# A change to a kernel

A Trainium2 kernel in Tile. Each change is traced through the code before it is run; then its result is given, and at the end why.

## The inputs

From the reference program:

~~~python
D_MODEL = 2048
BATCH = 1
SEQ = 256
DEPTH = 2
D_A = D_MODEL // 2
A_HEAD = 128
A_HEADS = D_A // A_HEAD
A_CHUNK = 128
D_B = D_MODEL // 2
B_GROUPS = 4
B_GROUP = D_B // B_GROUPS
B_WINDOWS = (2, 4, 8, 16)
D_C = D_MODEL
C_HEAD = 128
C_HEADS = D_C // C_HEAD
C_CHUNK = 64
D_FF = 5632
CONV_W = 3
N_EVEN = (DEPTH + 1) // 2
N_ODD = DEPTH // 2
ALPHA = (2 * DEPTH) ** 0.25
BETA = (8 * DEPTH) ** -0.25
LN_EPS = 1e-5
kernel_name = 'hybrid_gmlp_pool_hgrn2_convffn_deepnorm'
_first_inputs = setup_inputs
_narrow_inputs = setup_inputs
~~~

The reference program's inputs, by name, type and shape:

~~~text
x: float32 [1, 256, 2048]
ev_w_in: float32 [1, 2048, 3072]
ev_ln_v_g: float32 [1, 1024]
ev_ln_v_b: float32 [1, 1024]
ev_w_s: float32 [1, 8, 128, 128]
ev_b_s: float32 [1, 8, 128]
ev_w_pool: float32 [1, 4, 256, 256]
ev_pool_scale: float32 [1, 1024]
ev_w_out: float32 [1, 2048, 2048]
od_w_in: float32 [1, 2048, 8192]
od_norm_g: float32 [1, 2048]
od_w_out: float32 [1, 2048, 2048]
lb_param: float32 [2, 2048]
ffn_w_up: float32 [2, 2048, 11264]
ffn_conv_w: float32 [2, 3, 11264]
ffn_conv_b: float32 [2, 11264]
ffn_w_down: float32 [2, 5632, 2048]
ln1_g: float32 [2, 2048]
ln1_b: float32 [2, 2048]
ln2_g: float32 [2, 2048]
ln2_b: float32 [2, 2048]
~~~

## The kernel

This version passes the check below. Parts that the changes do not touch are left out, as marked.

~~~python
from contextlib import ExitStack
import numpy as np
import concourse.bass as bass
import concourse.tile as tile
from concourse import mybir
from concourse._compat import with_exitstack
F32 = mybir.dt.float32
F32R = mybir.dt.float32r
BF16 = mybir.dt.bfloat16
U8 = mybir.dt.uint8
AF = mybir.ActivationFunctionType
ALU = mybir.AluOpType
AX = mybir.AxisListType
PSUM = bass.MemoryType.PSUM
P = 128
S = 256
D = 2048
DFF = 5632
NF = DFF // P
EPS = 1e-5
ALPHA = float(np.float32(4.0 ** 0.25))
WIN = (2, 4, 8, 16)
SKEW = 3
UNIT_R = ("P1", "s", "P7", "s", "P3", "P2", "P6", "o", "P5", "o", "P4", "s", "s")
UNIT = ("P1", "s", "P2", "s", "P3", "o", "P7", "o", "P6", "o", "P5", "o", "P4", "s", "s")
BUFS = 3
EDGE = 244
class Weights:
    def __init__(self, nc, raw, hl, ahead):
        self.nc, self.raw, self.hl, self.ahead = nc, raw, hl, ahead
        self.feeds, self.loads = [], ([], [])
        self.n_load = [0, 0]
        self.phase = self.open = 0
        self.n_cast = self.n_take = self.n_prep = 0
        self.ring = {}
        self.done = {}
        self.on_pool = set()
    def _load(self, ap, tag):
        r = {"ap": ap, "tag": tag, "last": None, "tile": None, "then": None, "phase": self.phase}
        self.loads[tag != "w"].append(r)
        return r
    def _feed(self, r, uses=(), prep=None, after=None):
        n = len(self.feeds)
        for u in (r, *uses):
            u["last"] = n
        self.feeds.append({"r": r, "prep": prep, "after": after})
    def std(self, aps):
        for ap in aps:
            self._feed(self._load(ap, "w"))
    def quad(self, aps, rest, others=()):
        nc = self.nc
        r12, r11, r22, r21 = (self._load(aps[i], f"q{i}") for i in (3, 0, 2, 1))
        rest, others = iter(rest), iter(others)
        def flat(r):
            return r["tile"].rearrange("p k n -> p (k n)")
        def t3():
            nc.gpsimd.dma_start(flat(r12), flat(r22), accum_op=ALU.add)
        def t2():
            nc.vector.tensor_tensor(out=r11["tile"], in0=r11["tile"], in1=r12["tile"], op=ALU.add)
            nc.gpsimd.dma_start(flat(r21), flat(r11), accum_op=ALU.add)
        def t1():
            nc.vector.tensor_tensor(out=r22["tile"], in0=r11["tile"], in1=r22["tile"], op=ALU.subtract)
        r22["then"] = t3
        products = {"P1": (r11,), "P2": (r21,), "P3": (r22,), "P7": (r12,), "P6": (r11, (r12, r21), t2),
                    "P5": (r22, (r11,), t1), "P4": (r21, (r11,))}
        for f in UNIT:
            if f in products:
                self._feed(*products[f])
            else:
                ap = next(rest if f == "s" else others, None)
                if ap is not None:
                    self.std([ap])
    def chain(self, aps, rest, others=()):
        nc = self.nc
        a, b = self._load(aps[3], "qa"), self._load(aps[2], "qb")
        rest, others = iter(rest), iter(others)
        def add(ap):
            nc.gpsimd.dma_start(a["tile"].rearrange("p k n -> p (k n)"), ap, accum_op=ALU.add)
        def t1():
            nc.vector.tensor_tensor(out=b["tile"], in0=a["tile"], in1=b["tile"], op=ALU.subtract)
            add(aps[1])
        a["then"] = lambda: add(aps[2])
        products = {"P7": (a, (), None, lambda: add(aps[0])), "P3": (b,), "P6": (a, (b,), None, t1),
                    "P5": (b,), "P4": (a,)}
        plain = {"P1": aps[0], "P2": aps[1]}
        for f in UNIT_R:
            if f in products:
                self._feed(*products[f])
            else:
                ap = plain[f] if f in plain else next(rest if f == "s" else others, None)
                if ap is not None:
                    self.std([ap])
    def load(self, pieces=1, between=None, kind=0):
        r = self.loads[kind][self.n_load[kind]]
        tag = r["tag"]
        r["tile"] = w = self.raw[kind].tile([P, 4, 512], F32, name=f"w{kind}_{self.n_load[kind]}", tag=tag)
        n = 4 // pieces
        for k in range(0, 4, n):
            if between is not None:
                between(k)
            self.nc.sync.dma_start(w[:, k:k + n].rearrange("p k n -> p (k n)"),
                                   r["ap"][:, k * 512:(k + n) * 512])
        if r["then"]:
            r["then"]()
        self.ring.setdefault(tag, []).append(r)
        self.n_load[kind] += 1
    def room(self, kind):
        if kind not in self.raw or self.n_load[kind] == len(self.loads[kind]):
            return False
        r = self.loads[kind][self.n_load[kind]]
        if kind and r["phase"] != self.open:
            return False
        tag = r["tag"]
        ring = self.ring.get(tag, [])
        n = 1 if kind else BUFS
        return len(ring) < n or ring[-n]["last"] < self.n_cast
    def prep(self, upto):
        while self.n_prep < min(len(self.feeds), upto):
            p = self.feeds[self.n_prep]["prep"]
            if p:
                p()
            self.n_prep += 1
    def cast(self, pieces=1, between=None):
        i = self.n_cast
        w = self.feeds[i]["r"]["tile"]
        h = self.hl.tile([P, 4, 512], F32R, name=f"wh{i}", tag="wh")
        l = self.hl.tile([P, 4, 512], F32R, name=f"wl{i}", tag="wl")
        if i in self.on_pool:
            pieces, eng = 4, self.nc.gpsimd
        else:
            eng = self.nc.vector
        n = 4 // pieces
        self.prep(i + 1)
        for k in range(0, 4, n):
            if between is not None:
                between(k)
            sl = slice(k, k + n)
            self.nc.scalar.activation(h[:, sl], w[:, sl], AF.Copy)
            if k == 0:
                self.prep(i + 2)
            eng.tensor_tensor(out=l[:, sl], in0=w[:, sl], in1=h[:, sl].bitcast(F32), op=ALU.subtract)
        self.done[i] = (h, l)
        self.n_cast += 1
        if self.feeds[i]["after"]:
            self.feeds[i]["after"]()
    def more(self):
        for kind in (1, 0):
            while self.room(kind):
                self.load(kind=kind)
    def take(self):
        i = self.n_take
        self.more()
        while self.n_cast < min(len(self.feeds), i + 1 + self.ahead):
            self.cast()
            self.more()
        self.n_take += 1
        return self.done.pop(i)
@with_exitstack
def block_kernel(ctx: ExitStack, tc: tile.TileContext, a, out):
    nc = tc.nc
    V, A, G, T = nc.vector, nc.scalar, nc.gpsimd, nc.tensor
    const = ctx.enter_context(tc.tile_pool(name="const", bufs=1))
    small = ctx.enter_context(tc.tile_pool(name="small", bufs=2))
    edge = ctx.enter_context(tc.tile_pool(name="edge", bufs=1))
    resid = ctx.enter_context(tc.tile_pool(name="resid", bufs=1))
    acts = ctx.enter_context(tc.tile_pool(name="acts", bufs=1))
    gbp = ctx.enter_context(tc.tile_pool(name="gbp", bufs=1))
    raw = {0: ctx.enter_context(tc.tile_pool(name="raw", bufs=BUFS))}
    hl = ctx.enter_context(tc.tile_pool(name="hl", bufs=3))
    dram = ctx.enter_context(tc.tile_pool(name="dram", bufs=1, space=bass.MemoryType.DRAM))
    acc = ctx.enter_context(tc.tile_pool(name="acc", bufs=1, space=PSUM))
    banks = ["ps0", "ps1", "ps2", "ps3"]
    aux = ctx.enter_context(tc.tile_pool(name="aux", bufs=4, space=PSUM))
    W = Weights(nc, raw, hl, 2)
# ... lines 175 to 177 left out
        W.std([a["w_ev_out"][c, g] for g in (2, 3, 0, 1)])
    def plan_ffn(l):
        W.on_pool |= {len(W.feeds) + i for i in range(2)}
        up, down = a["w_up"][l], a["w_down"][l]
        W.phase += 1
        for p in range(11):
            if p == 0:
                W.std([up[0, g] for g in range(4)])
                W.std([up[11, g] for g in range(4)])
                continue
            now = [down[c, p - 1] for c in range(4 if p < 10 else 2)]
            W.quad([up[p, 0], up[p, 1], up[11 + p, 1], up[11 + p, 0]],
                   [up[p, 2], up[p, 3], up[11 + p, 2], up[11 + p, 3]], now)
        W.std([down[c, 9] for c in (2, 3)])
        W.std([down[c, 10] for c in range(4)])
    plan_ffn(0)
    W.on_pool |= {len(W.feeds) + i for i in range(2)}
    W.phase += 1
    wi, wo = a["w_od_in"], a["w_od_out"]
    for hg in range(4):
        n_out = 2 if hg < 3 else 1
        for u, (c1, c2) in enumerate(((4 + hg, 12 + hg), (hg, 8 + hg))):
            if hg == 0 and u == 0:
                W.std([wi[c, g] for c in (c1, c2) for g in range(4)])
            else:
                outs = [wo[c, hg - 1] for c in range(u * n_out, (u + 1) * n_out)] if hg else []
                W.chain([wi[c1, 0], wi[c1, 1], wi[c2, 1], wi[c2, 0]],
                        [wi[c1, 2], wi[c1, 3], wi[c2, 2], wi[c2, 3]], outs)
    W.std([wo[c, 2] for c in (2, 3)])
    W.std([wo[c, 3] for c in range(4)])
    plan_ffn(1)
    edge.tile([P, EDGE], F32, name="edge")
    cst = const.tile([P, 3, P], F32, name="cst")
    ident, tri, aft = (cst[:, i] for i in range(3))
    mhalf = const.tile([P, 4], F32, name="mhalf")
    G.memset(mhalf, -0.5)
    def new_T(kind, g, pool=acts):
        h = pool.tile([P, 4, S], F32R, name=f"{kind}h{g}", tag=f"{kind}h{g}")
        l = pool.tile([P, 4, S], F32R, name=f"{kind}l{g}", tag=f"{kind}l{g}")
        return h, l
    def split(dst, src, hs, scale=None):
        h, l = dst[0][hs], dst[1][hs]
        if scale is None:
            A.activation(h, src, AF.Copy)
            V.tensor_tensor(out=l, in0=src, in1=h.bitcast(F32), op=ALU.subtract)
        else:
            A.activation(h, src, AF.Copy, scale=scale)
            V.scalar_tensor_tensor(out=l, in0=src, scalar=scale, in1=h.bitcast(F32),
                                   op0=ALU.mult, op1=ALU.subtract)
    XT = [new_T("x", g) for g in range(4)]
    with tc.tile_pool(name="xload", bufs=2) as xl:
        wz = xl.tile([P, 512], BF16, name="wz")
        V.memset(wz, 0.0)
        pz = aux.tile([P, 512], F32, name="pz", tag="aux")
        for _ in range(10):
            T.matmul(pz, wz[:, 0:P], wz, start=True, stop=True)
        xr = [xl.tile([P, 4, S], F32, name="xr", bufs=4) for _ in range(4)]
        def xload(g, ks):
            nc.sync.dma_start(xr[g][:, ks], a["xT"][g].rearrange("p (k s) -> p k s", k=4)[:, ks])
        W.load(4, lambda k: xload(0, np.s_[k:k + 1]))
        for g in range(1, 4):
            xload(g, np.s_[0:4])
            W.load(4)
        W.cast(4, lambda k: split(XT[0], xr[0][:, k], np.s_[:, k]))
        split(XT[1], xr[1], np.s_[:, :, :])
        W.cast(4)
        for g in (2, 3):
            split(XT[g], xr[g], np.s_[:, :, :])
            W.cast(4)
    x_t = [resid.tile([P, D], F32, name=f"x{t}", tag=f"x{t}") for t in range(2)]
    waiting = []
    def later(n, fn):
        waiting.append([n, fn])
    def tick(n=1):
        due = []
        for w in waiting:
            w[0] -= n
        while True:
            due = [w for w in waiting if w[0] <= 0]
            if not due:
                return
            for w in due:
                waiting.remove(w)
                w[1]()
    def chunk(Ts, n, after, head=False, tail=False):
        ps = [acc.tile([P, 512], F32, name="ps", tag=b) for b in banks[:2]]
        banks[:] = banks[2:] + banks[:2]
        def mm(gi, w, t, ks=range(4)):
            h, l = w
            xh, xl_ = Ts[gi]
            ts = slice(t * P, (t + 1) * P)
            for k in ks:
                for i, (s, m) in enumerate(((xh, h), (xh, l), (xl_, h))):
                    T.matmul(ps[t], s[:, k, ts], m[:, k],
                             start=(gi == 0 and k == 0 and i == 0),
                             stop=(gi == n - 1 and k == 3 and i == 2))
        order = list(range(n))
        first = order[:SKEW] if head else []
        last = order[-SKEW:] if tail else []
        ws = [W.take() for _ in first]
        for t in range(2):
            for gi, w in zip(first, ws):
                mm(gi, w, t)
        for gi in order[len(first):n - len(last)]:
            if gi == n - 1:
                tick(9)
            w = W.take()
            for ks in ((0, 1), (2, 3)):
                for t in range(2):
                    mm(gi, w, t, ks)
                tick(0.5)
        if tail:
            tick(9)
        ws = [W.take() for _ in last]
        for t in range(2):
            for gi, w in zip(last, ws):
                mm(gi, w, t)
            after(t, ps[t])
    def combine(Ts, a21, a11, s3, o):
        sh = gbp.tile([P, 4, 4, P], F32R, name="sh", tag="g")
        sl = gbp.tile([P, 4, 4, P], F32R, name="sl", tag="b")
        t0, t1 = np.s_[:, :, 0:P], np.s_[:, :, P:S]
        def whole(f, g, ts):
            V.tensor_tensor(out=f, in0=Ts[g][0][ts].bitcast(F32), in1=Ts[g][1][ts].bitcast(F32), op=ALU.add)
        def put(i, f):
            split((sh[:, i], sl[:, i]), f, np.s_[:, :, :])
        whole(a21, 0, t1)
        whole(a11, 0, t0)
        V.tensor_tensor(out=s3, in0=a11, in1=a21, op=ALU.add)
        put(2, s3)
        whole(o, 1, t1)
        V.tensor_tensor(out=a21, in0=a21, in1=o, op=ALU.subtract)
        put(0, a21)
        V.scalar_tensor_tensor(out=a11, in0=a21, scalar=-1.0, in1=a11, op0=ALU.mult, op1=ALU.subtract)
        put(1, a11)
        whole(o, 1, t0)
        V.tensor_tensor(out=o, in0=o, in1=a11, op=ALU.add)
        put(3, o)
        return [(sh[:, i], sl[:, i]) for i in range(4)]
    def strassen(Ts, Ss, tile_of, done, others=(), unit=UNIT):
        bx, b11, b12, b21 = (acc.tile([P, 512], F32, name="ps", tag=b) for b in banks)
        banks[:] = [banks[i] for i in (1, 3, 0, 2)]
        started = set()
        def mm(bank_, w, sta, ts):
            for k in range(4):
                for i, (x, m) in enumerate(((sta[0], w[0]), (sta[0], w[1]), (sta[1], w[0]))):
                    T.matmul(bank_, x[:, k, ts], m[:, k], start=(id(bank_) not in started),
                             stop=(k == 3 and i == 2), skip_group_check=True)
                    started.add(id(bank_))
                if k == 1:
                    tick(0.25)
            tick(0.25)
        t0, t1, al = slice(0, P), slice(P, S), slice(0, P)
        r = {}
        def snap(name, tag=None):
            r[name] = tile_of(name, tag)
            A.activation(r[name], bx, AF.Copy)
        def p1():
            mm(bx, W.take(), Ts[0], t0)
            snap("p1")
        def p2():
            mm(b11, W.take(), Ts[1], t0)
        def p3():
            mm(b12, W.take(), Ss[3], al)
        def p7():
            mm(bx, W.take(), Ss[2], al)
            snap("p17", "p17")
            V.tensor_tensor(out=r["p17"], in0=r["p17"], in1=r["p1"], op=ALU.subtract)
        def p6():
            mm(bx, W.take(), Ss[1], al)
            snap("u3")
        def p5():
            mm(bx, W.take(), Ss[0], al)
            snap("z")
            V.tensor_tensor(out=r["p1"], in0=r["p1"], in1=b11, op=ALU.add)
            V.tensor_tensor(out=r["z"], in0=r["p17"], in1=r["z"], op=ALU.subtract)
        def p4():
            mm(b21, W.take(), Ts[1], t1)
            V.tensor_tensor(out=r["u3"], in0=b21, in1=r["u3"], op=ALU.subtract)
            done(0, [r["p1"], r["u3"]])
        def plain(g, c):
            w = W.take()
            for b, ts in (((b11, t0), (b21, t1)) if c == 0 else ((b12, t0), (bx, t1))):
                mm(b, w, Ts[g], ts)
        products = {"P1": p1, "P2": p2, "P3": p3, "P7": p7, "P6": p6, "P5": p5, "P4": p4}
        groups, others = iter(((2, 0), (3, 0), (2, 1), (3, 1))), iter(others)
# ... lines 364 to 379 left out
    def bank(mms):
        prev = None
        for i, (o, l, r) in enumerate(mms):
            ins = T.matmul(o, l, r, start=(i == 0), stop=(i == len(mms) - 1))
            if prev is not None:
                tc.add_manual_dep(ins.ins, prev.ins.name,
                                  mybir.DependencyInfo(mybir.DependencyClass.NoSync, mybir.DependencyReason.DATA),
                                  reason="one PSUM bank")
            prev = ins
    def transpose(dst, src):
        T.transpose(dst, src, ident)
    def rsqrt(dst, src, n, scale=None):
        if scale is None:
            V.tensor_scalar(out=dst, in0=src, scalar1=EPS, scalar2=None, op0=ALU.add)
        else:
            V.tensor_scalar(out=dst, in0=src, scalar1=scale, scalar2=EPS, op0=ALU.mult, op1=ALU.add)
        G.tensor_tensor(out=dst, in0=dst, in1=mhalf[:, 0:n], op=ALU.pow)
    def moments(st):
        mv = small.tile([P, 2], F32, name="mv")
        V.bn_aggr(mv, st)
        rs = small.tile([P, 1], F32, name="rs")
        rsqrt(rs, mv[:, 1:2], 1)
        return mv[:, 0:1], rs
    def normalize(dst, src, mean, rs, g, b):
        V.scalar_tensor_tensor(out=dst, in0=src, scalar=mean, in1=g, op0=ALU.subtract, op1=ALU.mult)
        V.scalar_tensor_tensor(out=dst, in0=dst, scalar=rs, in1=b, op0=ALU.mult, op1=ALU.add)
    def transpose_split(dst, src, t):
        pt = aux.tile([P, 4, P], F32, name="pt", tag="aux")
        for k in range(4):
            transpose(pt[:, k], src[:, k * P:(k + 1) * P])
        split(dst, pt, np.s_[:, :, t * P:(t + 1) * P])
    def load_gb(g_ap, b_ap, n=D, eng=G):
        g = gbp.tile([P, D], F32, name="g", tag="g")
        b = gbp.tile([P, D], F32, name="b", tag="b")
        eng.dma_start(g[:, 0:n], g_ap.rearrange("(o n) -> o n", o=1).broadcast_to([P, n]))
        eng.dma_start(b[:, 0:n], b_ap.rearrange("(o n) -> o n", o=1).broadcast_to([P, n]))
        return g, b
    def out_proj(Ts_by_chunk, n, scale_first, g_ap=None, b_ap=None, order=None, final=False):
        last = g_ap is not None
        if last:
            gt, bt = load_gb(g_ap, b_ap)
            sts = [small.tile([P, 4, 6], F32, name=f"st{t}") for t in range(2)]
            new = [new_T("x", g) for g in range(4)] if not final else None
        for c in range(4):
            cs = slice(c * 512, (c + 1) * 512)
            def after(t, ps):
                xs = x_t[t][:, cs]
                if scale_first:
                    V.scalar_tensor_tensor(out=xs, in0=xs, scalar=ALPHA, in1=ps, op0=ALU.mult, op1=ALU.add)
                else:
                    V.tensor_tensor(out=xs, in0=xs, in1=ps, op=ALU.add)
                if not last:
                    return
                V.bn_stats(sts[t][:, c], xs)
                if c < 3:
                    return
                mean, rs = moments(sts[t])
                for q in range(4):
                    qs = slice(q * 512, (q + 1) * 512)
                    normalize(x_t[t][:, qs], x_t[t][:, qs], mean, rs, gt[:, qs], bt[:, qs])
                    if final:
                        nc.sync.dma_start(out[t * P:(t + 1) * P, qs], x_t[t][:, qs])
                    else:
                        transpose_split(new[q], x_t[t][:, qs], t)
            chunk(Ts_by_chunk, n, after, tail=(last and c == 3))
        return new if last else None
    def product(ps, w, sta, t):
        for k in range(4):
            for i, (x, m) in enumerate(((sta[0], w[0]), (sta[0], w[1]), (sta[1], w[0]))):
                T.matmul(ps, x[:, k, t * P:(t + 1) * P], m[:, k], start=(k == 0 and i == 0),
                         stop=(k == 3 and i == 2))
    def add_x(t, c, ps, scale):
        xs = x_t[t][:, c * 512:(c + 1) * 512]
        if scale:
            V.scalar_tensor_tensor(out=xs, in0=xs, scalar=ALPHA, in1=ps, op0=ALU.mult, op1=ALU.add)
        else:
            V.tensor_tensor(out=xs, in0=xs, in1=ps, op=ALU.add)
        return xs
    def down(c, Ts, scale):
        w = W.take()
        for t in range(2):
            ps = aux.tile([P, 512], F32, name="pd", tag="aux")
            product(ps, w, Ts, t)
            tick(0.5)
            add_x(t, c, ps, scale)
    def last_down(get, g_ap, b_ap, final):
        gt, bt = load_gb(g_ap, b_ap)
        sts = [small.tile([P, 4, 6], F32, name=f"st{t}") for t in range(2)]
        new = [new_T("x", g) for g in range(4)] if not final else None
        pool_of = {}
        def out_bank(t, c):
            if t == 0 or c == 0:
                b = banks.pop(0)
                banks.append(b)
                return acc.tile([P, 512], F32, name="ps", tag=b)
            return aux.tile([P, 512], F32, name="pd", tag="aux")
        def after(t, c, ps):
            V.bn_stats(sts[t][:, c], add_x(t, c, ps, False))
        def norm(t):
            mean, rs = moments(sts[t])
            for q in range(4):
                qs = slice(q * 512, (q + 1) * 512)
                normalize(x_t[t][:, qs], x_t[t][:, qs], mean, rs, gt[:, qs], bt[:, qs])
                if final:
                    nc.sync.dma_start(out[t * P:(t + 1) * P, qs], x_t[t][:, qs])
                else:
                    transpose_split(new[q], x_t[t][:, qs], t)
        tick(9)
        Ts = get()
        w = W.take()
        for t in range(2):
            ps = out_bank(t, 0)
            product(ps, w, Ts, t)
            after(t, 0, ps)
        ws = [W.take() for _ in range(3)]
        for t in range(2):
            for c, w in zip((1, 2, 3), ws):
                ps = out_bank(t, c)
                product(ps, w, Ts, t)
                after(t, c, ps)
            norm(t)
        return new
    lb_d = dram.tile([16, P], F32, name="lb_d")
    def lower_bound():
        lp = small.tile([P, 2, 16], F32, name="lp", bufs=1)
        nc.sync.dma_start(lp, a["lbT"].rearrange("p (l h) -> p l h", l=2))
        mx = small.tile([P, 16], F32, name="mx", bufs=1)
        V.tensor_tensor(out=mx, in0=lp[:, 0], in1=lp[:, 1], op=ALU.max)
        for l in range(2):
            V.tensor_tensor(out=lp[:, l], in0=lp[:, l], in1=mx, op=ALU.subtract)
        A.activation(lp, lp, AF.Exp)
        V.tensor_tensor(out=mx, in0=lp[:, 0], in1=lp[:, 1], op=ALU.add)
        V.reciprocal(mx, mx)
        for l in range(2):
            V.tensor_tensor(out=lp[:, l], in0=lp[:, l], in1=mx, op=ALU.mult)
        V.tensor_tensor(out=lp[:, 1], in0=lp[:, 0], in1=lp[:, 1], op=ALU.add)
        V.tensor_tensor(out=lp[:, 1], in0=lp[:, 1], in1=lp[:, 0], op=ALU.subtract)
        def store():
            pl = aux.tile([16, P], F32, name="pl", tag="aux")
            transpose(pl, lp[:, 1])
            row = small.tile([16, P], F32, name="row", bufs=1)
            A.activation(row, pl, AF.Copy)
            nc.sync.dma_start(lb_d, row)
        later(1, store)
    ymix = ExitStack()
    yp = ymix.enter_context(tc.tile_pool(name="ymix0", bufs=1))
    YT = [new_T("y", g, yp) for g in range(4)]
    with tc.tile_pool(name="work0", bufs=1) as wk:
        v_t = [wk.tile([P, 1024], F32, name=f"v{t}") for t in range(2)]
        b_t = [wk.tile([P, 1024], F32, name=f"xb{t}") for t in range(2)]
        ws = wk.tile([P, 8, P], F32, name="ws")
        bs = wk.tile([P, 8], F32, name="bs")
        psc = wk.tile([P, 8], F32, name="psc")
        band = wk.tile([P, 4, 384], F32, name="band")
        def loads0():
            gb = load_gb(a["ln_v_g"], a["ln_v_b"], 1024, nc.sync)
            nc.sync.dma_start(ws, a["w_sT"].rearrange("p (h t) -> p h t", h=8))
            nc.sync.dma_start(bs, a["b_sT"])
            nc.sync.dma_start(psc, a["pool_scT"])
            nc.sync.dma_start(cst, a["cst"][:, 0:384].rearrange("p (k n) -> p k n", k=3))
            nc.sync.dma_start(band, a["cst"][:, 512:2048].rearrange("p (w n) -> p w n", w=4))
            for h in range(8):
                G.affine_select(ws[:, h], ws[:, h], pattern=[[1, P]], compare_op=ALU.is_ge, fill=0.0,
                                base=0, channel_multiplier=-1)
            return gb
        stv = [wk.tile([P, 2, 6], F32, name=f"stv{t}") for t in range(2)]
        def after_v(c):
            def f(t, ps):
                vs = v_t[t][:, c * 512:(c + 1) * 512]
                A.activation(vs, ps, AF.Gelu_apprx_tanh)
                V.bn_stats(stv[t][:, c], vs)
                if c == 1:
                    mean, rs = moments(stv[t])
                    normalize(v_t[t], v_t[t], mean, rs, gv[:, 0:1024], bv[:, 0:1024])
            return f
        def gate(t):
            for q in range(2):
                pg = aux.tile([P, 4, P], F32, name="pg", tag="aux")
                for k in range(4):
                    h = 4 * q + k
                    T.matmul(pg[:, k], ws[:, h], v_t[t][:, h * P:(h + 1) * P], start=True, stop=True)
                for k in range(4):
                    h = 4 * q + k
                    A.activation(v_t[t][:, h * P:(h + 1) * P], pg[:, k], AF.Identity, bias=bs[:, h:h + 1])
        def after_b(c):
            def f(t, ps):
                A.activation(b_t[t][:, c * 512:(c + 1) * 512], ps, AF.Copy)
            return f
        def pool(gi):
            wp = wk.tile([P, 2, S], F32, name="wp", bufs=2)
            G.dma_start(wp, a["w_pool"][gi].rearrange("(k p) n -> p k n", p=P))
            pT = wk.tile([P, 2, S], F32, name="pT", tag="u", bufs=2)
            pp = aux.tile([P, 2, S], F32, name="pp", tag="aux")
            mms = []
            for k in range(2):
                cs = slice(gi * S + k * P, gi * S + (k + 1) * P)
                mms += [(pp[:, k], b_t[0][:, cs], band[:, gi, 0:S]),
                        (pp[:, k, P:S], b_t[1][:, cs], band[:, gi, S:384])]
            bank(mms)
            A.activation(pT, pp, AF.Copy)
            py = aux.tile([P, 2, S], F32, name="py", tag="aux")
            bank([(py[:, d], wp[:, k, d * P:(d + 1) * P], pT[:, k]) for d in range(2) for k in range(2)])
            for d in range(2):
                kb = (gi % 2) * 2 + d
                split(YT[2 + gi // 2], py[:, d], np.s_[:, kb, :], scale=psc[:, gi * 2 + d:gi * 2 + d + 1])
        def after_u(c):
            def f(t, ps):
                u = wk.tile([P, 512], F32, name="u", bufs=2)
                A.activation(u, ps, AF.Gelu_apprx_tanh)
                V.tensor_tensor(out=u, in0=u, in1=v_t[t][:, c * 512:(c + 1) * 512], op=ALU.mult)
                later(1, lambda: transpose_split(YT[c], u, t))
            return f
        chunk(XT, 4, after_v(0))
        gv, bv = loads0()
        chunk(XT, 4, after_v(1))
        lower_bound()
        for t in range(2):
            nc.sync.dma_start(x_t[t], a["x"][t * P:(t + 1) * P])
        chunk(XT, 4, after_b(0))
        later(1, lambda: gate(0))
        later(2, lambda: gate(1))
        chunk(XT, 4, after_b(1))
        for gi in range(4):
            later(1 + gi, lambda gi=gi: pool(gi))
        chunk(XT, 4, after_u(0))
        chunk(XT, 4, after_u(1))
        XT = out_proj([YT[g] for g in (2, 3, 0, 1)], 4, True, a["ln1_g"][0], a["ln1_b"][0])
    ymix.close()
    def ffn(l, XT, final):
        with ExitStack() as pools:
            wk = pools.enter_context(tc.tile_pool(name=f"workf{l}", bufs=1))
            raw[1] = pools.enter_context(tc.tile_pool(name=f"rawq{l}", bufs=1))
            W.open += 1
            cwp = pools.enter_context(tc.tile_pool(name=f"cw{l}", bufs=1))
            cw = cwp.tile([P, 4, 2 * NF], F32, name="cw")
            G.dma_start(cw, a["conv"][l].rearrange("p (j n) -> p j n", j=4))
            def h_tile(name="h", tag=None):
                return wk.tile([P, 512], F32, name=name, tag=tag or "h", bufs=1 if tag else 4)
            GT = {}
            def post(p, part, hs, hc):
                o = wk.tile([P, 4, S], F32, name="hc", tag="hc", bufs=2)
                hc[part] = o
                if part == 1:
                    GT[p] = tuple(wk.tile([P, 4, S], F32R, name=f"y{i}", tag=f"y{i}", bufs=2) for i in "hl")
                for kk in range(2):
                    pt = aux.tile([P, 2, S], F32, name="ph", tag="aux")
                    for k in range(2):
                        for tt in range(2):
                            fs = slice((2 * kk + k) * P, (2 * kk + k + 1) * P)
                            transpose(pt[:, k, tt * P:(tt + 1) * P], hs[tt][:, fs])
                    two = np.s_[:, 2 * kk:2 * kk + 2]
                    for k in range(2):
                        blk = part * NF + p * 4 + 2 * kk + k
                        ob = o[:, 2 * kk + k]
                        A.activation(ob, pt[:, k], AF.Identity, scale=cw[:, 2, blk:blk + 1],
                                     bias=cw[:, 3, blk:blk + 1])
                        for s, w in ((2, 0), (1, 1)):
                            V.scalar_tensor_tensor(
                                out=ob[:, s:S], in0=pt[:, k, 0:S - s], scalar=cw[:, w, blk:blk + 1],
                                in1=ob[:, s:S], op0=ALU.mult, op1=ALU.add)
                    if part == 0:
                        A.activation(o[two], o[two], AF.Silu)
                    else:
                        V.tensor_tensor(out=o[two], in0=o[two], in1=hc[0][two], op=ALU.mult)
                        split(GT[p], o[two], two)
            def ready(p):
                hc = {}
                return lambda part, hs: later(0.5 if part and p == 10 else 1, lambda: post(p, part, hs, hc))
            def conv(part, done):
                hs = [h_tile() for _ in range(2)]
                def f(t, ps):
                    A.activation(hs[t], ps, AF.Copy)
                    if t == 1:
                        done(part, hs)
                return f
            done = ready(0)
            chunk(XT, 4, conv(0, done), head=True)
            tmp = [wk.tile([P, 4, S], F32, name="cmb", tag="hc", bufs=2) for _ in range(2)]
            XS = combine(XT, *(v[:, :, ts] for v in tmp for ts in (np.s_[0:P], np.s_[P:S])))
            chunk(XT, 4, conv(1, done))
            for p in range(1, 11):
                downs = [lambda c=c, p=p: down(c, GT[p - 1], p == 1) for c in range(4)]
                strassen(XT, XS, h_tile, ready(p), downs[:4 if p < 10 else 2])
            for fn in downs[2:]:
                fn()
            XT = last_down(lambda: GT[10], a["ln2_g"][l], a["ln2_b"][l], final)
            del raw[1]
        return XT
    XT = ffn(0, XT, False)
    with ExitStack() as pools:
        yp = pools.enter_context(tc.tile_pool(name="ymix1", bufs=1))
        raw[1] = pools.enter_context(tc.tile_pool(name="rawq", bufs=1))
        wk = pools.enter_context(tc.tile_pool(name="work1", bufs=1))
        W.open += 1
        YT = []
        tri_r = wk.tile([P, P], F32R, name="tri_r")
        A.activation(tri_r, tri, AF.Copy)
        aft_r = wk.tile([P, P], F32R, name="aft_r")
        A.activation(aft_r, aft, AF.Copy)
        msk = wk.tile([P, 4, P], U8, name="msk")
        for k in range(4):
            V.tensor_copy(msk[:, k], tri)
        att = [wk.tile([P, 4, P], F32, name=f"att{t}") for t in range(2)]
        for t in range(2):
            G.memset(att[t], 0.0)
        heads = [slice(k * P, (k + 1) * P) for k in range(4)]
        lo, hi = slice(0, 64), slice(64, P)
        rows = {}
        def row(name, ap):
            r = wk.tile([P, 512], F32, name=name, tag="row", bufs=1)
            G.dma_start(r, ap.broadcast_to([P, 512]))
            return r
        def bounds(hg):
            rows["lb"] = row("lb", lb_d[4 * hg:4 * hg + 4].rearrange("(o h) p -> o (h p)", o=1))
            rows["omlb"] = wk.tile([P, 512], F32, name="omlb", bufs=1)
            V.tensor_scalar(out=rows["omlb"], in0=rows["lb"], scalar1=-1.0, scalar2=1.0, op0=ALU.mult, op1=ALU.add)
        bounds(0)
        def heads4(hg):
            qs = slice(hg * 512, (hg + 1) * 512)
            eb, kd, ke, kx, qd, qx, vv, o_s, st, gg = {}, {}, {}, {}, {}, {}, {}, {}, {}, {}
            def tile_f(name="f"):
                return wk.tile([P, 512], F32, name=name, tag="ta", bufs=2)
            def tile_g(name="gg"):
                return wk.tile([P, 512], F32, name=name, tag="gg", bufs=2)
            def tile_i(name="vv"):
                return wk.tile([P, 512], F32, name=name, tag="vv", bufs=2)
            def after_f(t, ps, f):
                kh = wk.tile([P, 512], F32, name="kh", tag="tb", bufs=2)
                A.activation(f, ps, AF.Sigmoid)
                V.tensor_tensor(out=f, in0=f, in1=rows["omlb"], op=ALU.mult)
                V.tensor_tensor(out=f, in0=f, in1=rows["lb"], op=ALU.add)
                if t == 1:
                    rows["ng"] = row("ng", a["norm_g"][qs].rearrange("(o n) -> o n", o=1))
                V.tensor_scalar(out=kh, in0=f, scalar1=-1.0, scalar2=1.0, op0=ALU.mult, op1=ALU.add)
                A.activation(f, f, AF.Ln)
                fh = wk.tile([P, 512], F32R, name="fh", tag="fh", bufs=1)
                fl = wk.tile([P, 512], F32R, name="fl", tag="fl", bufs=1)
                split((fh, fl), f, np.s_[:, :])
                later(1.5 + t, lambda: gates(t, fh, fl, kh))
            def gates(t, fh, fl, kh):
                pb = aux.tile([P, 4, P], F32, name="pb", tag="aux")
                bank([(pb[:, k], w[:, hs], tri_r) for k, hs in enumerate(heads) for w in (fh, fl)])
                eb[t] = wk.tile([P, 4, P], F32, name="eb", tag="eb", bufs=2)
                kd[t] = wk.tile([P, 4, P], F32, name="kd", tag="kd", bufs=2)
                kx[t] = wk.tile([P, 4, 64], F32, name="kx", tag="kx", bufs=2)
                end = small.tile([P, 4, 1], F32, name="end")
# ... lines 726 to 730 left out
                if t == 0:
                    pe = aux.tile([P, 512], F32, name="pe", tag="aux")
                    bank([(pe, aft_r, w) for w in (fh, fl)])
                    ke[0] = wk.tile([P, 512], F32, name="ke", tag="ke", bufs=1)
                    A.activation(ke[0], pe, AF.Exp)
                    V.tensor_tensor(out=ke[0], in0=ke[0], in1=kh, op=ALU.mult)
                pk = aux.tile([P, 4, P], F32, name="pk", tag="aux")
# ... lines 738 to 741 left out
            def after_q(t, q):
                s = wk.tile([P, 512], F32, name="sg", tag="fh", bufs=1)
                A.activation(s, q, AF.Sigmoid)
                V.tensor_tensor(out=q, in0=s, in1=q, op=ALU.mult)
                later(1 + t / 2, lambda: queries(t, q))
            def queries(t, q):
                pq = aux.tile([P, 4, P], F32, name="pq", tag="aux")
                for k in range(4):
                    transpose(pq[:, k], q[:, heads[k]])
                if t == 1:
                    dec = small.tile([P, 4, 1], F32, name="dec")
# ... lines 753 to 755 left out
                if t == 1:
                    qx[1] = wk.tile([P, 4, P], F32, name="qx", tag="fh", bufs=1)
                    V.tensor_copy(qx[1][:, :, lo], qd[1][:, :, lo])
                    for k in range(4):
                        V.tensor_scalar(out=qx[1][:, k, hi], in0=qd[1][:, k, hi], scalar1=dec[:, k],
                                        scalar2=None, op0=ALU.mult)
                later(1, lambda: scores(t))
            def scores(t):
                pa = aux.tile([P, 4, P], F32, name="pa", tag="aux")
                for k in range(4):
                    T.matmul(pa[:, k], kd[t][:, k], qd[t][:, k], start=True, stop=True)
                V.copy_predicated(att[t], msk, pa)
                px = aux.tile([64, 4, 64], F32, name="px", tag="aux")
                for k in range(4):
                    T.matmul(px[:, k], kx[t][:, k], qd[t][:, k, hi], start=True, stop=True)
                A.activation(att[t][lo, :, hi], px, AF.Copy)
            def after_i(t, v):
                vv[t] = v
                if t == 0:
                    later(0.5, state)
                later((1 + t) / (1 if hg < 3 else 2), lambda: outputs(t))
            def state():
                pu = aux.tile([P, 4, P], F32, name="pu", tag="aux")
                for k, hs in enumerate(heads):
                    T.matmul(pu[:, k], ke[0][:, hs], vv[0][:, hs], start=True, stop=True)
                st[0] = wk.tile([P, 4, P], F32, name="st", tag="fl", bufs=1)
                A.activation(st[0], pu, AF.Copy)
            def outputs(t):
                po = aux.tile([P, 512], F32, name="po", tag="aux")
                mms = [(po[:, hs], att[t][:, k], vv[t][:, hs]) for k, hs in enumerate(heads)]
                if t == 1:
                    mms += [(po[:, hs], qx[1][:, k], st[0][:, k]) for k, hs in enumerate(heads)]
                bank(mms)
                o = wk.tile([P, 512], F32, name="o", tag="tb", bufs=2)
                A.activation(o, po, AF.Copy)
                sq = wk.tile([P, 4, P], F32, name="sq", tag="vv", bufs=2)
                A.activation(sq, o.rearrange("p (k n) -> p k n", k=4), AF.Square)
                ss = small.tile([P, 4], F32, name="ss")
                V.tensor_reduce(ss, sq, axis=AX.X, op=ALU.add)
                rsqrt(ss, ss, 4, scale=1.0 / P)
                for k, hs in enumerate(heads):
                    V.scalar_tensor_tensor(out=o[:, hs], in0=o[:, hs], scalar=ss[:, k:k + 1], in1=rows["ng"][:, hs],
                                           op0=ALU.mult, op1=ALU.mult)
                V.tensor_tensor(out=o, in0=o, in1=gg[t], op=ALU.mult)
                if t == 0:
                    if hg < 3:
                        y = [yp.tile([P, 4, S], F32R, name=f"y{i}", tag=f"y{i}") for i in "hl"]
                    else:
                        y = raw[1].tile([P, 2, 4, S], F32R, name="y3", tag="qa")
                        y = [y[:, i] for i in range(2)]
                    YT.append(tuple(y))
                if t == 1 and hg < 3:
                    bounds(hg + 1)
                later(1 if hg < 3 else 0.5, lambda: transpose_split(YT[hg], o, t))
            def after_g(t, ps, g):
                A.activation(g, ps, AF.Sigmoid)
                gg[t] = g
            def unit(tile1, tile2, done1, done2, downs):
                def tile_of(name, tag):
                    if tag:
                        return wk.tile([P, 512], F32, name=name, tag=tag, bufs=1)
                    return (tile1 if name in ("p1", "u3") else tile2)(name)
                def done(c, tiles):
                    for t in range(2):
                        (done1, done2)[c](t, tiles[t])
                strassen(XT, XS[0], tile_of, done, downs, UNIT_R)
            n_out = 2 if hg < 3 else 1
            downs = [lambda c=c: down(c, YT[hg - 1], hg == 1) for c in range(4)] if hg else []
            if hg == 0:
                chunk(XT, 4, lambda t, ps: after_f(t, ps, tile_f()), head=True)
                tmp = [wk.tile([P, 4, P], F32, name="cmb", tag=g, bufs=2) for g in ("eb", "eb", "kd", "kd")]
                XS.append(combine(XT, *tmp))
                chunk(XT, 4, lambda t, ps: after_g(t, ps, tile_g()))
            else:
                unit(tile_f, tile_g, lambda t, v: after_f(t, v, v), lambda t, v: after_g(t, v, v), downs[:n_out])
            unit(tile_f, tile_i, after_q, after_i, downs[n_out:2 * n_out])
            return downs[2 * n_out:]
        XS = []
        for hg in range(4):
            rest = heads4(hg)
        for fn in rest:
            fn()
        XT = last_down(lambda: YT[3], a["ln1_g"][1], a["ln1_b"][1], False)
        del raw[1]
    ffn(1, XT, True)
def _constants():
    c = np.zeros((P, 2048), np.float32)
    s = np.arange(P)[:, None]
    t = np.arange(P)[None, :]
    same = (s // 64) == (t // 64)
    c[:, 0:128] = s == t
    c[:, 128:256] = same & (s <= t)
    c[:, 256:384] = s > t
    pos = np.arange(1, S + 1)
    rows = np.arange(S)[:, None]
    cols = np.arange(S)[None, :]
    for i, w in enumerate(WIN):
        full = ((rows <= cols) & (rows > cols - w)) / np.minimum(pos, w)[None, :].astype(np.float32)
        full = full.astype(np.float32) - (rows == cols).astype(np.float32)
        o = 512 + i * 384
        c[:, o:o + 256] = full[0:P]
        c[:, o + 256:o + 384] = full[P:, P:]
    return c
def _tiles(w):
    lead = w.shape[:-2]
    k, n = w.shape[-2:]
    w = w.reshape(lead + (k // 512, 4, P, n // 512, 512))
    m = len(lead)
    w = np.transpose(w, tuple(range(m)) + (m + 3, m, m + 2, m + 1, m + 4))
    return np.ascontiguousarray(w).reshape(lead + (n // 512, k // 512, P, 2048))
def _layout(i):
# ... lines 867 to 870 left out
    r = {
# ... lines 872 to 888 left out
        "conv": conv,
        "ln1_g": f["ln1_g"], "ln1_b": f["ln1_b"], "ln2_g": f["ln2_g"], "ln2_b": f["ln2_b"],
    }
    return {k: np.ascontiguousarray(v) for k, v in r.items()}
def kernel(**inputs):
# ... lines 894 to 897 left out
    for name, v in _layout(inputs).items():
        arrays[f"in_{name}"] = v
        args[name] = nc.dram_tensor(f"in_{name}", v.shape, mybir.dt.from_np(v.dtype), kind="ExternalInput").ap()
    o = nc.dram_tensor("out_0", (S, D), F32, kind="ExternalOutput").ap()
# ... lines 902 to 906 left out
~~~

## The check

Each version is built for the chip and then run in the instruction-level simulator with its race detector on. The run must end, and the outputs must be finite and agree with the reference within bounds. A version can fail by a data race, a semaphore race, a deadlock, NaN or inf, wrong values, a read of memory that it has not written, or a refusal by the build. The simulator fills memory that was never written with NaN and refuses most reads of bytes that still belong to an earlier tile. Tile gives a tile its slot at its first write; tiles of one tag take their slots in the order in which the code first writes them, while other ready work may be reordered; a deadlock over slots is found when the kernel is built.

## Change 1, to the kernel above

~~~diff
--- before.py
+++ after.py
@@ -21,7 +21,9 @@
 ALPHA = float(np.float32(4.0 ** 0.25))
 WIN = (2, 4, 8, 16)
 SKEW = 3
-UNIT_R = ("P1", "s", "P7", "s", "P3", "P2", "P6", "o", "P5", "o", "P4", "s", "s")
+UNIT_R = (("P1", "P7", "s", "P3", "s", "P6", "P2", "P5", "s", "P4", "s"),
+          ("P1", "s", "P7", "s", "P3", "P2", "P6", "o", "P5", "s", "P4", "s"),
+          ("P1", "s", "P7", "s", "P3", "P2", "P6", "o", "P5", "o", "P4", "s", "s"))
 UNIT = ("P1", "s", "P2", "s", "P3", "o", "P7", "o", "P6", "o", "P5", "o", "P4", "s", "s")
 BUFS = 3
 EDGE = 244
@@ -35,6 +37,7 @@
         self.ring = {}
         self.done = {}
         self.on_pool = set()
+        self.extra = {}
     def _load(self, ap, tag):
         r = {"ap": ap, "tag": tag, "last": None, "tile": None, "then": None, "phase": self.phase}
         self.loads[tag != "w"].append(r)
@@ -73,6 +76,7 @@
     def chain(self, aps, rest, others=()):
         nc = self.nc
         a, b = self._load(aps[3], "qa"), self._load(aps[2], "qb")
+        unit = UNIT_R[len(others)]
         rest, others = iter(rest), iter(others)
         def add(ap):
             nc.gpsimd.dma_start(a["tile"].rearrange("p k n -> p (k n)"), ap, accum_op=ALU.add)
@@ -83,7 +87,7 @@
         products = {"P7": (a, (), None, lambda: add(aps[0])), "P3": (b,), "P6": (a, (b,), None, t1),
                     "P5": (b,), "P4": (a,)}
         plain = {"P1": aps[0], "P2": aps[1]}
-        for f in UNIT_R:
+        for f in unit:
             if f in products:
                 self._feed(*products[f])
             else:
@@ -123,8 +127,9 @@
     def cast(self, pieces=1, between=None):
         i = self.n_cast
         w = self.feeds[i]["r"]["tile"]
-        h = self.hl.tile([P, 4, 512], F32R, name=f"wh{i}", tag="wh")
-        l = self.hl.tile([P, 4, 512], F32R, name=f"wl{i}", tag="wl")
+        pool, tags = (self.raw[1], self.extra[i]) if i in self.extra else (self.hl, ("wh", "wl"))
+        h = pool.tile([P, 4, 512], F32R, name=f"wh{i}", tag=tags[0])
+        l = pool.tile([P, 4, 512], F32R, name=f"wl{i}", tag=tags[1])
         if i in self.on_pool:
             pieces, eng = 4, self.nc.gpsimd
         else:
@@ -178,6 +183,7 @@
         W.std([a["w_ev_out"][c, g] for g in (2, 3, 0, 1)])
     def plan_ffn(l):
         W.on_pool |= {len(W.feeds) + i for i in range(2)}
+        W.extra[len(W.feeds) + 3] = ("q1", "q3")
         up, down = a["w_up"][l], a["w_down"][l]
         W.phase += 1
         for p in range(11):
@@ -189,9 +195,11 @@
             W.quad([up[p, 0], up[p, 1], up[11 + p, 1], up[11 + p, 0]],
                    [up[p, 2], up[p, 3], up[11 + p, 2], up[11 + p, 3]], now)
         W.std([down[c, 9] for c in (2, 3)])
+        W.extra[len(W.feeds)] = ("q1", "q3")
         W.std([down[c, 10] for c in range(4)])
     plan_ffn(0)
     W.on_pool |= {len(W.feeds) + i for i in range(2)}
+    W.extra[len(W.feeds) + 3] = ("qa", "qb")
     W.phase += 1
     wi, wo = a["w_od_in"], a["w_od_out"]
     for hg in range(4):
@@ -272,12 +280,16 @@
                              start=(gi == 0 and k == 0 and i == 0),
                              stop=(gi == n - 1 and k == 3 and i == 2))
         order = list(range(n))
-        first = order[:SKEW] if head else []
+        first = order if head else []
         last = order[-SKEW:] if tail else []
         ws = [W.take() for _ in first]
         for t in range(2):
             for gi, w in zip(first, ws):
                 mm(gi, w, t)
+            if first:
+                after(t, ps[t])
+        if first:
+            return
         for gi in order[len(first):n - len(last)]:
             if gi == n - 1:
                 tick(9)
@@ -462,42 +474,48 @@
             product(ps, w, Ts, t)
             tick(0.5)
             add_x(t, c, ps, scale)
-    def last_down(get, g_ap, b_ap, final):
+    def last_down(get, g_ap, b_ap, final, n_skew=4):
         gt, bt = load_gb(g_ap, b_ap)
         sts = [small.tile([P, 4, 6], F32, name=f"st{t}") for t in range(2)]
         new = [new_T("x", g) for g in range(4)] if not final else None
-        pool_of = {}
-        def out_bank(t, c):
-            if t == 0 or c == 0:
-                b = banks.pop(0)
-                banks.append(b)
-                return acc.tile([P, 512], F32, name="ps", tag=b)
-            return aux.tile([P, 512], F32, name="pd", tag="aux")
+        def out_bank():
+            b = banks.pop(0)
+            banks.append(b)
+            return acc.tile([P, 512], F32, name="ps", tag=b)
         def after(t, c, ps):
             V.bn_stats(sts[t][:, c], add_x(t, c, ps, False))
-        def norm(t):
-            mean, rs = moments(sts[t])
-            for q in range(4):
-                qs = slice(q * 512, (q + 1) * 512)
-                normalize(x_t[t][:, qs], x_t[t][:, qs], mean, rs, gt[:, qs], bt[:, qs])
-                if final:
-                    nc.sync.dma_start(out[t * P:(t + 1) * P, qs], x_t[t][:, qs])
-                else:
-                    transpose_split(new[q], x_t[t][:, qs], t)
+        def norm(t, q, mean, rs):
+            qs = slice(q * 512, (q + 1) * 512)
+            normalize(x_t[t][:, qs], x_t[t][:, qs], mean, rs, gt[:, qs], bt[:, qs])
+            if final:
+                nc.sync.dma_start(out[t * P:(t + 1) * P, qs], x_t[t][:, qs])
+            else:
+                transpose_split(new[q], x_t[t][:, qs], t)
         tick(9)
         Ts = get()
-        w = W.take()
-        for t in range(2):
-            ps = out_bank(t, 0)
-            product(ps, w, Ts, t)
-            after(t, 0, ps)
-        ws = [W.take() for _ in range(3)]
-        for t in range(2):
-            for c, w in zip((1, 2, 3), ws):
-                ps = out_bank(t, c)
+        for c in range(4 - n_skew):
+            w = W.take()
+            for t in range(2):
+                ps = out_bank()
                 product(ps, w, Ts, t)
                 after(t, c, ps)
-            norm(t)
+        skewed = range(4 - n_skew, 4)
+        ws = [W.take() for _ in skewed]
+        for c, w in zip(skewed, ws):
+            ps = out_bank()
+            product(ps, w, Ts, 0)
+            after(0, c, ps)
+        mean, rs = moments(sts[0])
+        todo = list(range(4))
+        for c, w in zip(skewed, ws):
+            ps = out_bank()
+            product(ps, w, Ts, 1)
+            while len(todo) > 3 - c:
+                norm(0, todo.pop(0), mean, rs)
+            after(1, c, ps)
+        mean, rs = moments(sts[1])
+        for q in range(4):
+            norm(1, q, mean, rs)
         return new
     lb_d = dram.tile([16, P], F32, name="lb_d")
     def lower_bound():
@@ -609,7 +627,6 @@
         with ExitStack() as pools:
             wk = pools.enter_context(tc.tile_pool(name=f"workf{l}", bufs=1))
             raw[1] = pools.enter_context(tc.tile_pool(name=f"rawq{l}", bufs=1))
-            W.open += 1
             cwp = pools.enter_context(tc.tile_pool(name=f"cw{l}", bufs=1))
             cw = cwp.tile([P, 4, 2 * NF], F32, name="cw")
             G.dma_start(cw, a["conv"][l].rearrange("p (j n) -> p j n", j=4))
@@ -655,6 +672,7 @@
             done = ready(0)
             chunk(XT, 4, conv(0, done), head=True)
             tmp = [wk.tile([P, 4, S], F32, name="cmb", tag="hc", bufs=2) for _ in range(2)]
+            W.open += 1
             XS = combine(XT, *(v[:, :, ts] for v in tmp for ts in (np.s_[0:P], np.s_[P:S])))
             chunk(XT, 4, conv(1, done))
             for p in range(1, 11):
@@ -670,7 +688,6 @@
         yp = pools.enter_context(tc.tile_pool(name="ymix1", bufs=1))
         raw[1] = pools.enter_context(tc.tile_pool(name="rawq", bufs=1))
         wk = pools.enter_context(tc.tile_pool(name="work1", bufs=1))
-        W.open += 1
         YT = []
         tri_r = wk.tile([P, P], F32R, name="tri_r")
         A.activation(tri_r, tri, AF.Copy)
@@ -697,6 +714,7 @@
         def heads4(hg):
             qs = slice(hg * 512, (hg + 1) * 512)
             eb, kd, ke, kx, qd, qx, vv, o_s, st, gg = {}, {}, {}, {}, {}, {}, {}, {}, {}, {}
+            parts = [0, 0]
             def tile_f(name="f"):
                 return wk.tile([P, 512], F32, name=name, tag="ta", bufs=2)
             def tile_g(name="gg"):
@@ -769,11 +787,16 @@
                 for k in range(4):
                     T.matmul(px[:, k], kx[t][:, k], qd[t][:, k, hi], start=True, stop=True)
                 A.activation(att[t][lo, :, hi], px, AF.Copy)
+                both(t)
             def after_i(t, v):
                 vv[t] = v
                 if t == 0:
                     later(0.5, state)
-                later((1 + t) / (1 if hg < 3 else 2), lambda: outputs(t))
+                both(t)
+            def both(t):
+                parts[t] += 1
+                if parts[t] == 2:
+                    later(1 if hg < 3 else 0.5, lambda: outputs(t))
             def state():
                 pu = aux.tile([P, 4, P], F32, name="pu", tag="aux")
                 for k, hs in enumerate(heads):
@@ -806,7 +829,7 @@
                     YT.append(tuple(y))
                 if t == 1 and hg < 3:
                     bounds(hg + 1)
-                later(1 if hg < 3 else 0.5, lambda: transpose_split(YT[hg], o, t))
+                later(1.5 if hg < 3 else 0.5, lambda: transpose_split(YT[hg], o, t))
             def after_g(t, ps, g):
                 A.activation(g, ps, AF.Sigmoid)
                 gg[t] = g
@@ -818,11 +841,12 @@
                 def done(c, tiles):
                     for t in range(2):
                         (done1, done2)[c](t, tiles[t])
-                strassen(XT, XS[0], tile_of, done, downs, UNIT_R)
+                strassen(XT, XS[0], tile_of, done, downs, UNIT_R[len(downs)])
             n_out = 2 if hg < 3 else 1
             downs = [lambda c=c: down(c, YT[hg - 1], hg == 1) for c in range(4)] if hg else []
             if hg == 0:
                 chunk(XT, 4, lambda t, ps: after_f(t, ps, tile_f()), head=True)
+                W.open += 1
                 tmp = [wk.tile([P, 4, P], F32, name="cmb", tag=g, bufs=2) for g in ("eb", "eb", "kd", "kd")]
                 XS.append(combine(XT, *tmp))
                 chunk(XT, 4, lambda t, ps: after_g(t, ps, tile_g()))
@@ -835,7 +859,7 @@
             rest = heads4(hg)
         for fn in rest:
             fn()
-        XT = last_down(lambda: YT[3], a["ln1_g"][1], a["ln1_b"][1], False)
+        XT = last_down(lambda: YT[3], a["ln1_g"][1], a["ln1_b"][1], False, n_skew=3)
         del raw[1]
     ffn(1, XT, True)
 def _constants():
~~~

### Trace

1. The diff in order.
   - `UNIT_R` becomes three orders, picked by the number of `others`.
   - `W.extra` sends one cast per listed feed to `raw[1]` tags (`q1`/`q3`, or `qa`/`qb`) instead of `wh`/`wl`.
   - `chain` picks `unit`.
   - `plan_ffn` marks relative feed 3 and `down[0, 10]`; the odd layer marks relative feed 3.
   - `chunk(head=True)` takes all four weights, runs t=0 then t=1, and returns without ticks.
   - `last_down` uses only the `acc` banks and spreads `norm(0, q)` between t=1 products.
   - `W.open += 1` moves after the head chunk.
   - `outputs(t)` is started by `both(t)`, and its transpose delay becomes 1.5 (0.5 for hg=3).
   - The last odd `last_down` gets `n_skew=3`.

2. Feed order against take order. `chain` gets `outs` of length 0 (hg=0), 2 (hg=1, 2) and 1 (hg=3). `strassen` gets `downs` of the same lengths, since `downs[n_out:2 * n_out]` is `[]` for hg=0. Each order has four "s" and as many "o" as its index. Both sides agree, so every product gets its own weight.

3. Values under `UNIT_R[0]`, "P1 P7 s P3 s P6 P2 P5 s P4 s".
   - The weight in `a` is read by P7, changed by its `after`, read by P6, changed again, and read by P4. `b` is read by P3 before `t1` rewrites it after P6, then by P5. The order holds.
   - In `strassen`, `p5` reads `b11`, which needs (2,0), (3,0) and P2; all come earlier.
   - `b21` at `p4` needs (2,0) and (3,0): present.
   - Could (2,1), which writes `bx`, come before the `z` snapshot? The third "s" follows P5 in orders 0 and 1, and P4 in order 2. `started` sets `start` on whichever matmul reaches a bank first, and only one `first_mm` per bank is wanted, as the Trainium skill says of the written bits. The loop in `strassen` itself is left out and not guessed.

4. Does `raw[1]` exist when an extra feed is cast? With `ahead` 2, the take of relative i casts up to i+2. Relative 3 is cast at the take of relative 1, inside the head chunk, after `raw[1]` is set. `down[0, 10]` is cast at the take of `down[2, 9]`, in `for fn in downs[2:]`, before `del raw[1]`.

5. Could an extra tile collide with a quad load of its tag? For the head, `room(1)` compares `r["phase"] != self.open`, and `open` rises only after the chunk; the loads come later in code and wait for the extra's matmuls. For `down[0, 10]`, the last users of `q1` (P4's cast) and `q3` (P7's cast, P6's `t2`) are already issued, and the next record belongs to another phase. In the odd layer `y3` takes `qa` long after relative 3 was consumed. Shapes are 8 KiB per partition on both sides, so no tag grows.

6. Is a kind-1 weight loaded before its cast after the late opening? On leaving the head chunk `n_cast` is 6 relative. The next take calls `more()` first, loading all four quads (or `qa`, `qb`). The first kind-1 feed is 8 in the FFN and 9 in the odd layer, so no `None` tile is cast.

7. Slots in `hl` (three). The head takes 0, 1, 2 in `hl` and 3 in `raw[1]`; casts 4 and 5 wait for 0 and 1. The matmuls of 0 to 3 need only casts 0 to 3, so no cycle. `last_down` with four taken holds `d0` in `q1`/`q3` and `d1..d3` in `hl`; the following phase's casts 0 and 1 wait for `d1` and `d2`. Those products need `acc` banks freed by `add_x` on VectorE, and nothing from the waiting casts. With `n_skew=3` the first weight is consumed before the other three are held.

8. `last_down` in detail. Banks rotate 0..3 for t=0, and bank 0 is reused for t=1 after the `add_x` that read it. `len(todo) > 3 - c` pops one block at each c=0..3; with `n_skew=3`, c=1 pops two. `todo` empties before `moments(sts[1])`, so `mean, rs` of row tile 0 are not rebound early. `norm(0, q)` touches only `x_t[0]`, after all its stats. The four `aux` slots now serve only the transposes here.

9. The head chunk's lost ticks. At FFN and odd entry `waiting` is empty: `last_down` calls `norm` directly, and the earlier `out_proj` drained at `tick(9)`. In the odd layer `after_f(1)` writes `fh` while `gates(0)` is not yet issued; `gates(0)` depends on no `fh(1)`, so it can run first and free the slot.

10. `outputs` timing, hg=0. Let T0 be `done(0)`. One "s" gives 1.0 of ticks, then `done(1)`. `scores(1)` runs at 2.5, `outputs(1)` at 3.5, `transpose_split` at 5.0. The next unit's first "o" is at 1 + 4.5 = 5.5, so `YT[0]` is complete. For hg=1 and 2 `done(1)` is at 2.0, the transpose at 5.0, the first "o" at 6.5.

11. Timing for hg=3, where a newly queued entry is not decremented by the same tick, so `tick(9)` cannot drain a chain. Is `YT[3]` complete at `get()`? `queries(0)` at 1.0 and `done(1)` at 1.0. The two remaining `down` calls tick at 1.5, 2.0, 2.5, 3.0. `state` and `queries(1)` run at 1.5; `scores(0)` at 2.0; `outputs(0)` and `scores(1)` at 2.5; the transpose of 0 and `outputs(1)` at 3.0. That queues the last transpose, which `tick(9)` runs before `Ts = get()`. The fit is exact, with no tick to spare, but it closes.

12. Does `outputs(1)` see `st[0]` and `qx[1]`? `state` is queued before `both` at 0.5 and runs no later than 1.5; `qx[1]` is written in `queries(1)` before `scores(1)`. `outputs(0)` is due before `outputs(1)`, so `YT.append` precedes. `sq` in tag `vv` comes after `state` and `po` have read `vv[0]`. `bounds(hg + 1)` follows the reads of `rows["ng"]`. The shared `ta` slots under the shorter hg=0 unit: `queries(1)` runs at 1.5, on the last tick of the following P1, before its `snap("p1")`.

13. No fault was found. The riskiest access is the read of `YT[3]` in the odd `last_down`, closed by `tick(9)` before `get()`, with the transpose queued at the last `down` tick. Second is the extra weight in `q1`/`q3`, closed by the moved `W.open += 1`. The unseen part of `strassen` leaves some doubt over ticks and tile slots. The forecast is a pass.

Verdict before the run: it passes the check (chance of passing: 81 in 100).

### Result

The version passed the check. It also gave the right result on a Trainium2 chip.

## Why change 1 passed

A near version deadlocked:

~~~text
DeadlockException: Deadlock detected!
Tile lb_7715 (needed by I-7716, InstDMACopy from kernel.py::701) is waiting for a slot of tag 'row' of pool 'work1' (bufs=1); all of that tag's slots are held by ng_7120.
Tile cmb_7129 (needed by I-7135, InstTensorTensor from kernel.py::314) is waiting for a slot of tag 'eb' of pool 'work1' (bufs=2); all of that tag's slots are held by cmb_7128, eb_7091.
Tile w1_42_7490 (needed by I-7491, InstDMACopy from kernel.py::105) is waiting for a slot of tag 'qa' of pool 'rawq' (bufs=1); all of that tag's slots are held by w1_40_7152.
[cut]
~~~

From that version to this one (the hunks that bear on the fault; 6 others are left out):

~~~diff
--- before.py
+++ after.py
@@ -288,5 +288,4 @@
                 mm(gi, w, t)
             if first:
-                tick(9)
                 after(t, ps[t])
         if first:
~~~

The place that could most easily have broken is the odd layer's `hg == 0` step. After the head chunk, `combine` takes four scratch tiles, `for g in ("eb", "eb", "kd", "kd")` with `bufs=2`. It therefore needs every slot of `eb`, a tag that `gates` also writes.

The near version had `tick(9)` before each `after(t, ps[t])`. `after_f(0)` queues `later(1.5 + t, lambda: gates(t, fh, fl, kh))`, so the tick before `after(1, ...)` ran `gates(0)` ahead of `combine`. The message agrees: eb_7091 is numbered before ng_7120, the row requested in `after_f(1)`. cmb_7128 got the other slot, and cmb_7129 waits for ever in `combine`. `eb[0]` is still to be read in `queries(0)` (reading lines left out), whose q comes from `unit` and is likely held up there behind P7, P3 and P6, which need `combine`'s result. The lb and `qa` waits are likely downstream.

In the passing version no tick lies between `after(0, ...)` and `XS.append(combine(XT, *tmp))`, so `gates(0)` is issued only in the following `after_g` chunk, once `combine` is through with the slots. The earlier kernel was protected alike: its `tick(9)` stood before both `after` calls. The rule, first writes of one tag taking slots in code order, comes from the checker's stated rules and the message.

The trace in hindsight. The forecast was right. No step tests the pair that nearly broke: `combine`'s tiles against `gates` in tags `eb` and `kd`. Step 1 noted "returns without ticks", the fact that protects it, but step 9 examined only `waiting` and `fh`, and step 13 named `YT[3]` and the extra weight as the riskiest accesses.

Step 12 is false in "runs no later than 1.5": for hg=1 and 2 `done(1)` falls at 2.0, so `state` runs at 2.5, still before `outputs(0)` at 3.0.

The tick sums of steps 10 and 11 recount correctly, but they place `done(1)` by the left-out end of `strassen`; step 3 leans on it too. The pass settles step 13's doubt about ticks and slots.

To carry over. When a change moves or adds `tick` calls around the point where deferred work is queued, list the tags which that work writes and check that no later scratch tile in code order needs all slots of one of them before the work's last reader.
